# A change to a kernel

A Trainium2 kernel in raw Bass. Each change is traced through the code before it is run; then its result is given, and at the end why.

## The inputs

From the reference program:

~~~python
D_MODEL = 1024
BATCH = 1
SEQ = 1024
DEPTH = 1
DEC_BATCH = 8
DEC_SEQ = 1
PAST_LEN = 2048
PAGE_SIZE = 128
HEADS_A = 16
KV_HEADS_A = 4
GROUP_A = HEADS_A // KV_HEADS_A
HEAD_DIM_A = D_MODEL // HEADS_A
WINDOW = 128
HEADS_B = 4
DK_B = D_MODEL // 2 // HEADS_B
DV_B = D_MODEL // HEADS_B
GATE_RANK = 16
GATE_TEMP = 16.0
GLA_CHUNK = 64
PEER_HEADS = 8
N_KEYS = 128
N_EXPERTS = N_KEYS * N_KEYS
PEER_TOPK = 16
PEER_DKEY = 256
PEER_DHALF = PEER_DKEY // 2
PEER_BLOCK = 256
EPS = 1e-6
COLS = (HEADS_A * HEAD_DIM_A, KV_HEADS_A * HEAD_DIM_A, KV_HEADS_A * HEAD_DIM_A,
        HEADS_B * DK_B, HEADS_B * DK_B, HEADS_B * DV_B, HEADS_B * DV_B,
        GATE_RANK, D_MODEL, D_MODEL)
IN_COLS = sum(COLS)
kernel_name = "hybrid_swa_gla_peer_step"
_drawn_inputs = setup_inputs
def setup_inputs(seed: int = 0) -> dict:
    key = jax.random.key(seed)
    ks = jax.random.split(key, 20)
    f32 = jnp.float32
    nrm = lambda k, shape, scale: jax.random.normal(k, shape, f32) * scale
    return {
        "x_prompt": nrm(ks[0], (BATCH, SEQ, D_MODEL), 1.0),
        "x_sample": nrm(ks[1], (DEC_BATCH, DEC_SEQ, D_MODEL), 1.0),
        "cache_k_win": nrm(ks[2], (DEPTH, DEC_BATCH, WINDOW, KV_HEADS_A, HEAD_DIM_A), 1.0),
        "cache_v_win": nrm(ks[3], (DEPTH, DEC_BATCH, WINDOW, KV_HEADS_A, HEAD_DIM_A), 1.0),
        "state_gla": nrm(ks[4], (DEPTH, DEC_BATCH, HEADS_B, DK_B, DV_B), 1.0),
        "norm1_g": 1.0 + nrm(ks[5], (DEPTH, D_MODEL), 0.05),
        "w_in": nrm(ks[6], (DEPTH, D_MODEL, IN_COLS), D_MODEL ** -0.5),
        "w_gla_gate": nrm(ks[7], (DEPTH, GATE_RANK, HEADS_B * DK_B), GATE_RANK ** -0.5),
        "b_gla_gate": nrm(ks[8], (DEPTH, HEADS_B * DK_B), 0.1),
        "attn_sinks": nrm(ks[9], (DEPTH, HEADS_A), 0.5),
        "gla_norm_g": 1.0 + nrm(ks[10], (DEPTH, DV_B), 0.05),
        "w_out": nrm(ks[11], (DEPTH, D_MODEL, D_MODEL), D_MODEL ** -0.5),
        "norm2_g": 1.0 + nrm(ks[12], (DEPTH, D_MODEL), 0.05),
        "peer_wq": nrm(ks[13], (DEPTH, D_MODEL, PEER_HEADS * PEER_DKEY), D_MODEL ** -0.5),
        "peer_subkeys": nrm(ks[14], (DEPTH, PEER_HEADS, 2, N_KEYS, PEER_DHALF), PEER_DHALF ** -0.5),
        "peer_u": nrm(ks[15], (DEPTH, N_EXPERTS, D_MODEL), D_MODEL ** -0.5),
        "peer_v": nrm(ks[16], (DEPTH, N_EXPERTS, D_MODEL), 0.5),
        "final_norm_g": 1.0 + nrm(ks[17], (D_MODEL,), 0.05),
    }
def setup_inputs(seed=0):
    import zlib
    import numpy as np
    out = dict(_drawn_inputs(seed))
    spreads = {}
    factors = {}
    for name, (base, spread) in spreads.items():
        noise = np.random.default_rng([zlib.crc32(name.encode()), seed]).standard_normal(out[name].shape)
        drawn = base * np.exp(spread * noise) if base else spread * noise
        out[name] = __import__('jax').numpy.asarray(drawn.astype(out[name].dtype))
    for name, factor in factors.items():
        out[name] = (out[name] * factor).astype(out[name].dtype)
    return out
~~~

## The kernel

This version passes the check below. Parts that the changes do not touch are left out, as marked.

~~~python
import numpy as np
import concourse.bass as bass
from concourse import mybir
from contextlib import ExitStack
P = 128
D = 1024
KC = D // P
SEQ = 1024
NS = 8
TILES = SEQ // P
CH = (2, 2, 2, 2)
NCH = len(CH)
TM = max(CH)
# ... lines 14 to 18 left out
HB, DK, DV = 4, 128, 256
# ... lines 20 to 78 left out
SEG_GSIZE = [2 if i >= WHOLE else GROUP for i in range(len(SEGS))]
# ... lines 80 to 122 left out
        self.sem, self.keys, self.n = sem, {k: i + 1 for i, k in enumerate(keys)}, 0
    def at(self, key):
        return self.keys[key]
# ... lines 126 to 131 left out
def pair_jobs(c):
    return [(t, min(2, CH[c] - t), P) for t in range(0, CH[c], 2)] + ([(ST, 1, NS)] if c == SC else [])
def gla_units(c):
    return [(h, t, n) for h in range(HB) for t, n, R in pair_jobs(c) if R == P]
def ga_after(c, n):
    h, t, k = gla_units(c)[n]
    return h if t + k == CH[c] else None
def mixer_order(c):
    NQ = 4 * CH[c]
    at, A, B = [("at", n) for n in range(NQ + 2)], [("factors", n) for n in range(len(gla_units(c)))], [("gla", n) for n in range(len(gla_units(c)))]
    if c == SC:
        at = [at[0]] + [x for n in range(1, NQ + 2) for x in (at[n], ("sat", n - 1))]
# ... lines 144 to 150 stand in the diff
    s = c == SC
    tokens = lambda w: w + 6 * s
    out = [(("norm", i), 12) for i in range(2)]
# ... lines 154 to 160 stand in the diff
    out += [(("q", q), 12) for q in range(HC + 1)] + ([(("sr", g), 18) for g in range(4)] if s else [])
    out += [(("rt", i), 9) for i in range(12)]
    return out
def marks(c):
    if c == 0:
        return {k: 0 for k, _ in stages(c)}
    lo = 0 if c == 1 else SEG_STEP[SEG_OF[FIRST[c - 1]]] - MARGIN
# ... lines 168 to 176 left out
def windows():
    out = [[(0, SAMPLE_IN[i], None), (SAMPLE_OUT, QUADS, "S")] for i in range(2)]
    for i in range(2):
        taken = [(LOAD_AT[n], SEGS[j] != "S" and j < WHOLE - 2 and OUT_AT[j] + 1, j) for n, (j, k) in enumerate(LOADS) if n % 2 == i]
        out.append(sorted(between(taken) + copied(i)))
    for i in range(2):
        out.append(between([(ACC_AT[j], STORE_AT[j] + 1, j) for j in range(i, WHOLE, 2)]))
    return out
def copied(i):
    out = []
    for j in range(i, WHOLE, 2):
        if SEGS[j] != "S":
            loads = [LOAD_AT[n] for n, (k, _) in enumerate(LOADS) if n % 2 == i and k > j]
            out.append((SEG_STEP[j] + (AHEAD if j else LAG), min([SEG_DONE[j]] + loads) - AHEAD, ("n2", j)))
    return out
def between(taken):
    out = [(0, taken[0][0] - AHEAD, None)] if taken[0][0] > AHEAD else []
    for (_, end, j), (begin, _, _) in zip(taken, taken[1:]):
        if end and end + AHEAD < begin - AHEAD:
            out.append((end + AHEAD, begin - AHEAD, j))
    return out
WINDOWS = windows()
def ring_places():
    places, count, last_use = {}, [0] * (RING + EXTRA), [(-1, r) for r in range(RING + EXTRA)]
    opens, closes, order = {}, {}, []
    for q in range(QW + DRAIN):
        rows = [("u", 2 * q + j) for j in range(2)] if q < QW else []
        rows += [("v", 2 * at + j) for at in SUMS[q] if at < QW for j in range(2)]
        for x in rows:
            here = [r for r in range(RING)] + [RING + e for e in range(EXTRA) if any(lo <= q < hi for lo, hi, _ in WINDOWS[e])]
            r = min(here, key=lambda r: last_use[r])
            if r >= RING:
                lo, hi, why = next(w for w in WINDOWS[r - RING] if w[0] <= q < w[1])
# ... lines 210 to 215 left out
            order.append(r)
# ... lines 217 to 222 left out
BY_PE = {"norm": 2.0, "fm": 0.8, "va": 0.8, "at": 1.0, "gate": 2.0, "gla": 1.45, "sgla": 1.3, "rb": 0.0, "gb": 0.0, "mg": 0.0,
         "wo": 0.0, "n2": 0.5, "q": 1.2, "sr": 2.0, "rt": 2.0}
def rows_by_pe():
    rate = [1.0] * QUADS
    for c in range(1, NCH):
        last = None
# ... lines 229 to 237 left out
    for r in rate:
        debt += r
        rows.append(max(0, min(2, int(debt + 0.5))))
# ... lines 241 to 244 left out
    return SEGS[ITEMS[x][0]] == "S" or x % 2 < PE_ROWS[SUM_STEP[x // 2]]
PE_ENDS = [(lambda xs: (xs[0], xs[-1]))([x for x, (j, _) in enumerate(ITEMS) if j == i and by_pe(x)]) for i in range(len(SEGS))]
DVE_ROWS = [[x for x, (j, _) in enumerate(ITEMS) if j == i and not by_pe(x)] for i in range(len(SEGS))]
def unit_point(c, i):
    kind, u = UNITS[i]
    if c == SC and (kind, u) == ("rb", 0):
        return ("sgla", 0)
# ... lines 252 to 258 stand in the diff
    for c in range(NCH):
        NQ = 4 * CH[c]
        tm = lambda kind, u, eng: [((kind, c, u, p[0]), eng) for p in pair_jobs(c)]
        for t, _ in tiles_of(c):
            jobs += [(("nT", c, t, g), "dve") for g in range(2)]
        for b in range(FMB):
            jobs.append((("fm", c, b), "act"))
        jobs += tm("va", 0, "act")
        for what, n in mixer_order(c):
            if what == "at":
                if n < NQ:
                    jobs += [(("S", c, n, g), "dve") for g in range(2)]
                    if n % CH[c] == 0:
                        jobs += tm("vb", n // CH[c], "act")
                if n >= 2:
                    jobs.append((("O", c, n - 2), "dve"))
                if 1 <= n <= NQ:
                    jobs += [(("PT", c, n - 1, g), "act") for g in range(2)]
            if what == "sat":
                jobs += [(k, "sat") for k in {0: [("sS",)], 4: [("sPT",)], 6: [("sO",)], 8: [("sOt", 0), ("sOt", 1)]}.get(n, [])]
            if what == "between":
                if c == SC + 1:
                    jobs += [(("eT",), "dve"), (("gT",), "dve")]
                if c == NCH - 1:
                    jobs.append((("kwin",), "dve"))
            if (what, n) == ("gate", 0):
                jobs += [(("gate", c, h), "dve") for h in range(HB)]
                if c == SC:
# ... lines 287 to 299 stand in the diff
            jobs.append((("kSt",), "dve"))
            for b in range(NS + 1):
                if b < NS:
                    jobs += [(("vB", b, g), "dve") for g in range(2)]
                if b:
                    jobs += [(("ogS", b - 1, g), "dve") for g in range(2)]
        for kind in ("rb", "gb"):
            for u in range(4):
                jobs += tm(kind, u, "act")
        for t, _ in tiles_of(c):
            jobs += [(("uT", c, t, g), "act") for g in range(2)]
        for u in range(4):
            jobs += tm("wo", u, "dve")
        for t, _ in tiles_of(c):
            jobs += [(("n2T", c, t, g), "act") for g in range(2)]
        for q in range(HC + 1):
            jobs += [(("q", c, q), "act")] if q < HC else []
            jobs += [(("s", c, q - 1), "dve")] if q >= 1 else []
        if c == SC:
            jobs += [(("sR", g), "dve") for g in range(4)]
    return jobs
BANKS = 4
FIRST_BANKS = 6
def bank_turns(jobs):
    first = next(i for i, (key, _) in enumerate(jobs) if key == ("nT", 1, 0, 0))
    bank_of, before, last = {}, {}, {}
    for i, (key, _) in enumerate(jobs):
        b = i % FIRST_BANKS if i < first else (i - first) % BANKS
        bank_of[key], before[key], last[b] = b, last.get(b), key
    return bank_of, before, [last[b] for b in range(BANKS, FIRST_BANKS)]
def build(nc, a, o):
# ... lines 331 to 334 left out
    with ctx:
# ... lines 336 to 353 left out
        state = sb("state", [P, HB, DV])
        glag = sb("glag", [P, DV])
        scT = sb("scT", [P, 2, P])
        kdTok = sb("kdTok", [P, 2, P])
# ... lines 358 to 407 left out
        vog = vgb[:, :].rearrange("p (t d) -> p t d", t=TM + 1)
# ... lines 409 to 458 left out
        jobs = psum_jobs()
        full = Signal(sem("full"), [k for k, _ in jobs])
        evac = {e: Signal(sem(f"evac_{e}"), [k for k, who in jobs if who == e]) for e in ("act", "dve", "sat")}
        owner = dict(jobs)
        bank_of, bank_before, bank_last = bank_turns(jobs)
        def B(key):
            return bank[bank_of[key]]
        def room(pe, key):
            before = bank_before[key]
            if before is not None:
                pe.wait_ge(evac[owner[before]].sem, evac[owner[before]].at(before))
            return B(key)
        def emptied(eng, key):
            eng.wait_ge(evac[owner[key]].sem, evac[owner[key]].at(key))
        def filled(eng, key):
            eng.wait_ge(full.sem, full.at(key))
# ... lines 475 to 510 left out
        sc_ready = Signal(sem("sc_ready"), [(c, n, j) for c, n in gk for j in range(gla_units(c)[n][2])])
# ... lines 512 to 582 left out
        def pool_quad(pool, q):
# ... lines 584 to 586 left out
            for kind, x in rows:
# ... lines 588 to 613 left out
                if (kind, x) in OPENS:
# ... lines 615 to 617 left out
                    elif why == "S":
                        pool.wait_ge(d_hs, stored(SC))
                        pool.wait_ge(d_ns, stored(SC))
                        pool.wait_ge(full.sem, full.at(("n2T", SC, ST, 1)))
# ... lines 622 to 675 left out
        def sp_program(sp):
# ... lines 677 to 692 left out
            for c in CC:
                NG = len(gla_units(c))
                for i, (kind, u) in enumerate(UNITS):
# ... lines 696 to 698 left out
                    if n >= WR:
                        last = unit_end(c, i - WR) if i >= WR else unit_end(c - 1, NU + i - WR)
                        sp.wait_ge(full.sem, full.at(last))
# ... lines 702 to 716 left out
                    if c == SC and (kind, u) == ("vb", 3):
                        emptied(sp, ("va", c, 0, ST))
                        sp.wait_ge(full.sem, full.at(("sS",)))
# ... lines 720 to 723 left out
                    if (kind, u) == ("rb", 1) and c == SC:
                        emptied(sp, ("st", c, NG - 1, gla_units(c)[-1][2] - 1))
                        sp.wait_ge(full.sem, full.at(("st", c, NG - 1, gla_units(c)[-1][2] - 1)))
                        for b in range(NS):
                            if b >= S0:
                                quads(MARKS[c][("sgla", b - S0 + 1)])
                                sp.wait_ge(full.sem, full.at(("ogS", b - S0, 1)))
# ... lines 731 to 747 left out
                    if (kind, u) == ("wo", 0):
# ... lines 749 to 752 left out
                        if c == SC:
                            sp.dma_start(vog[0:NS, ST, :], a["xs"]).then_inc(d_r[c], 16)
                        sp.dma_start(g2b, a["g2"].partition_broadcast(P)).then_inc(d_g2, 16)
                    if (kind, u) == ("wq", 1) and c < NCH - 1:
# ... lines 757 to 759 left out
                        sp.dma_start(o["h"][rows, :].rearrange("(t p) d -> p t d", p=P), vog[:, 0:CH[c], :]).then_inc(d_hs, 16)
                        if c == SC:
                            sp.dma_start(o["h"][SEQ:SEQ + NS, :], vog[0:NS, ST, :]).then_inc(d_hs, 16)
# ... lines 763 to 767 left out
                    if (kind, u) == ("wq", 2) and c + 1 < NCH:
                        sp.wait_ge(d_ns, stored(c))
                        sp.wait_ge(full.sem, full.at(("n2T", c, tiles_of(c)[-1][0], 1)))
# ... lines 771 to 778 left out
        def pe_quad(pe, q):
            mm = nc.tensor.matmul
# ... lines 781 to 802 left out
        def pe_sample_attention(pe, i):
            mm, tr = nc.tensor.matmul, nc.tensor.transpose
            if i == 0:
# ... lines 806 to 812 left out
                last.then_inc(full.sem, full.did(("sS",)))
            if i == 4:
                pe.wait_ge(smx.sem, smx.at("p"))
                tr(room(pe, ("sPT",))[:, 0:P], Ps, ident).then_inc(full.sem, full.did(("sPT",)))
            if i == 6:
# ... lines 818 to 824 left out
                last.then_inc(full.sem, full.did(("sO",)))
            if i == 8:
                emptied(pe, ("sO",))
                for g in range(2):
# ... lines 829 to 831 left out
                    last.then_inc(full.sem, full.did(("sOt", g)))
        def pe_sample_gla(pe, beside):
            mm, tr = nc.tensor.matmul, nc.tensor.transpose
# ... lines 835 to 837 left out
            last.then_inc(full.sem, full.did(("kSt",)))
            emptied(pe, ("vb", SC, 3, ST))
            pe.wait_ge(fmz, 1)
            for b in range(NS + 1):
                beside("sgla", b)
                if b < NS:
                    for g in range(2):
                        ps = room(pe, ("vB", b, g))
                        mm(ps[:, :], ident[0:NS, b:b + 1].broadcast_to((NS, P)), vog[0:NS, ST, g * 512:(g + 1) * 512], start=True, stop=True)\
                            .then_inc(full.sem, full.did(("vB", b, g)))
                if b:
                    pe.wait_ge(s0n.sem, s0n.at(b - 1))
                    for g in range(2):
# ... lines 851 to 854 left out
                        last.then_inc(full.sem, full.did(("ogS", b - 1, g)))
        def pe_program(pe):
            mm, tr = nc.tensor.matmul, nc.tensor.transpose
# ... lines 858 to 866 left out
            def token_major(c, kind, u, p):
# ... lines 868 to 875 left out
                last.then_inc(full.sem, full.did(key))
            def unit(c, kind, u):
                weights(c, kind, u)
                for p in pair_jobs(c):
                    token_major(c, kind, u, p)
            def turn(key, t, R, g):
# ... lines 882 to 885 left out
                last.then_inc(full.sem, full.did(key))
            pe.wait_ge(d_cst, 32)
            for c in CC:
                CT, NQ = CH[c] * P, 4 * CH[c]
                wide = CT + (NS if c == SC else 0)
                _, _, E, Qd, E0, _ = recurrence_room(c)
                def beside(*point):
                    if c:
                        quads(MARKS[c][point])
# ... lines 895 to 901 left out
                for b in range(FMB):
# ... lines 903 to 912 left out
                    last.then_inc(full.sem, full.did(("fm", c, b)))
# ... lines 914 to 916 left out
                def attention(n):
                    beside("at", n, 0)
                    if n < NQ:
# ... lines 920 to 922 left out
                        for g in range(2):
                            ps = room(pe, ("S", c, n, g))
                            for i in range(2):
                                last = mm(ps[:, i * 256:(i + 1) * 256], qaT[lo:lo + 64, 4 * Q + 2 * g + i, t * P:(t + 1) * P],
                                          kaT[lo:lo + 64, Q, t * P:(t + 2) * P], start=True, stop=True)
                            last.then_inc(full.sem, full.did(("S", c, n, g)))
                        if n % CH[c] == 0:
                            unit(c, "vb", n // CH[c])
                    if n >= 2:
                        m = n - 2
                        t, q = m // 4, m % 4
                        if m == 0:
                            emptied(pe, ("va", c, 0, pair_jobs(c)[-1][0]))
                        emptied(pe, ("PT", c, m, 1))
                        ps = room(pe, ("O", c, m))
                        for i in range(4):
                            for kb in range(2):
                                j = (2 * (i % 2) + kb) * P
                                last = mm(ps[:, i * HD:(i + 1) * HD], PT[:, m % 2, i // 2, j:j + P], va[:, t + kb, q * HD:(q + 1) * HD],
                                          start=(kb == 0), stop=(kb == 1))
                        last.then_inc(full.sem, full.did(("O", c, m)))
                    beside("at", n, 1)
                    if 1 <= n <= NQ:
                        m = n - 1
                        pe.wait_ge(p_ready.sem, p_ready.at((c, m)))
                        for g in range(2):
# ... lines 949 to 953 left out
                            last.then_inc(full.sem, full.did(("PT", c, m, g)))
                def between():
                    if c == SC + 1:
                        pe.wait_ge(routed.sem, routed.at(SC))
                        tr(room(pe, ("eT",))[:, 0:NS], eidS, ident[0:NS, 0:NS]).then_inc(full.sem, full.did(("eT",)))
                        tr(room(pe, ("gT",))[:, 0:NS], gateS, ident[0:NS, 0:NS]).then_inc(full.sem, full.did(("gT",)))
                    if c == NCH - 1:
# ... lines 961 to 963 left out
                        last.then_inc(full.sem, full.did(("kwin",)))
                def gate_scores():
                    beside("gate", 0)
                    pe.wait_ge(d_par, 96)
                    emptied(pe, ("fm", c, 18))
                    for h in range(HB):
                        ps = room(pe, ("gate", c, h))
                        mm(ps[:, 0:CT], wg[:, h * DK:(h + 1) * DK], zbT[:, 0:CT], start=True, stop=True)\
                            .then_inc(full.sem, full.did(("gate", c, h)))
                    if c == SC:
                        ps = room(pe, ("gateS",))
# ... lines 975 to 985 stand in the diff
                        tok = slice((t0 + j) * P, (t0 + j + 1) * P)
                        for g in range(2):
                            ps = room(pe, ("L", c, n, j, g))
                            for i in range(4):
                                l = 4 * g + i
                                kk, qq = (E[:, l, col], Qd[:, 1 + l, col]) if l < LV else (kbT[:, h, tok], qbT[:, h, tok])
                                last = mm(ps[:, i * P:(i + 1) * P], kk, qq, start=True, stop=True)
                            last.then_inc(full.sem, full.did(("L", c, n, j, g)))
                    ps = room(pe, ("kdT", c, n))
                    for j in range(nt):
                        last = tr(ps[:, j * P:(j + 1) * P], E[:, 7, j * P:(j + 1) * P], ident)
# ... lines 997 to 1018 stand in the diff
                    if what == "sat":
                        pe_sample_attention(pe, n)
                    if what == "between":
                        between()
                    if (what, n) == ("gate", 0):
                        gate_scores()
                    if what == "gla":
                        recurrence(n)
                    if what == "ga":
                        unit(c, "ga", n)
                if c == SC:
                    pe_sample_gla(pe, beside)
                for kind in ("rb", "gb"):
                    for u in range(4):
                        beside(kind, u)
                        unit(c, kind, u)
# ... lines 1035 to 1039 left out
                for t, R in tiles_of(c):
                    emptied(pe, ("uT", c, t, 1))
                for u in range(4):
                    beside("wo", u)
                    unit(c, "wo", u)
# ... lines 1045 to 1050 left out
                for t, R in tiles_of(c):
                    emptied(pe, ("n2T", c, t, 1))
                pe.wait_ge(d_keys, 16 * (c + 1))
                for q in range(HC + 1):
                    beside("q", q)
                    if q < HC:
# ... lines 1057 to 1059 left out
                        for k in range(KC):
                            last = mm(ps[:, 0:wide], w[:, k, (q % 2) * P:(q % 2 + 1) * P], nT[:, k, 0:wide], start=(k == 0), stop=(k == KC - 1))
                        last.then_inc(full.sem, full.did(("q", c, q)))
                    if q >= 1:
                        m = q - 1
                        emptied(pe, ("q", c, m))
                        ps = room(pe, ("s", c, m))
                        for t in range(CH[c]):
                            last = mm(ps[:, t * P:(t + 1) * P], qh[:, m % 2, t * P:(t + 1) * P], keysT[:, m, :], start=True, stop=True)
                        last.then_inc(full.sem, full.did(("s", c, m)))
                if c == SC:
                    for g in range(4):
                        ps = room(pe, ("sR", g))
                        for i in range(4):
                            last = mm(ps[0:NS, i * P:(i + 1) * P], qSs[:, 4 * g + i, :], keysT[:, 4 * g + i, :], start=True, stop=True)
                        last.then_inc(full.sem, full.did(("sR", g)))
# ... lines 1076 to 1078 left out
        def act_quad(act, q):
            A = nc.scalar.activation
            for i, s in enumerate(SEGS):
                if SEG_STEP[i] == q and s != "S":
# ... lines 1083 to 1094 left out
                    A(n2p[:, :], n2, ACT.Copy).then_inc(n2_in.sem, n2_in.did(i))
            for m, (at, x) in GROUP_STEP.items():
                if at + 1 == q:
# ... lines 1098 to 1100 left out
                    A(ag[:, m % 2, 0:width], dg[:, m % 2, 0:width], ACT.Gelu).then_inc(gelu_done, 1)
            for x in [2 * at + j for at in SUMS[q + 1] for j in range(2)]:
# ... lines 1103 to 1109 left out
                A(diag[:, n % DIAGS, :], ident, ACT.Copy, scale=wgt[:, m % 2, at:at + 1]).then_inc(diag_ready, 1)
            for i, s in enumerate(SEGS):
                if SEG_DONE[i] + 1 == q:
# ... lines 1113 to 1119 left out
                    A(fs[0:R, i % 2, 1:2], fs[0:R, i % 2, 0:1], ACT.Sqrt, scale=1.0 / D, bias=epst[0:R, 0:1]).then_inc(y_rms, 1)
        def act_program(act):
            A = nc.scalar.activation
# ... lines 1123 to 1127 left out
            def copy(dst, key, src, scale=1.0):
                A(dst, src, ACT.Copy, scale=scale).then_inc(evac["act"].sem, evac["act"].did(key))
            def norm_stats(c, i, src):
# ... lines 1131 to 1133 left out
                A(rs1[:, :], st1[:, :], ACT.Sqrt, scale=1.0 / D, bias=epst[:, 0:1]).then_inc(ss1.sem, ss1.did((c, i)))
# ... lines 1135 to 1139 left out
            def sigmoid(kind, c, u, p):
                p0, n, R = p
                key = (kind, c, u, p0)
                ps = filled(act, key)
                s = gate_used[key]
                if s >= 2:
                    act.wait_ge(sig_used.sem, sig_used.at(gates_k[s - 2]))
                A(sig[0:R, s % 2, 0:n, :], ps[0:R, 0:n * UC].rearrange("p (i c) -> p i c", i=n), ACT.Silu if kind == "rb" else ACT.Sigmoid)\
                    .then_inc(sig_ready.sem, sig_ready.did(key))
                act.wait_ge(sig_ready.sem, sig_ready.at(key))
                act.sem_inc(evac["act"].sem, evac["act"].did(key))
            def route_exp(c, t, R):
                act.wait_ge(sv_ready.sem, sv_ready.at((c, t)))
                x = gateS if R == NS else gate[:, slot_of(c, t), :]
                A(x, x, ACT.Exp).then_inc(ex_ready.sem, ex_ready.did((c, t)))
            act.wait_ge(init, 1)
            A(smS[:, 0:1], epst[:, :], ACT.Sqrt)
            for c in CC:
# ... lines 1158 to 1160 left out
                def beside(*point):
                    if c:
                        quads(MARKS[c][point])
# ... lines 1164 to 1167 left out
                else:
                    act.wait_ge(squares, 1)
                    A(rs1[:, :], st1[:, :], ACT.Sqrt, scale=1.0 / D, bias=epst[:, 0:1]).then_inc(ss1.sem, ss1.did((0, 0)))
# ... lines 1171 to 1203 left out
                def vb(u):
                    for p0, n, R in pair_jobs(c):
# ... lines 1206 to 1209 left out
                        copy(vog[0:R, p0:p0 + n, u * UC:(u + 1) * UC], key, ps[0:R, 0:n * UC].rearrange("p (i c) -> p i c", i=n))
                if c:
                    act.wait_ge(routed.sem, routed.at(c - 1))
                def attention(n):
# ... lines 1214 to 1217 left out
                    if n < NQ:
# ... lines 1219 to 1221 left out
                        for i in range(4):
                            A(Pb[:, n % 2, i, :], Pb[:, n % 2, i, :], ACT.Exp, bias=nm[:, s, i:i + 1], accum_out=rsum[:, s, i:i + 1])
                        A(esink[:, s, :], sk[:, s, :], ACT.Exp)
                        act.drain()
                        act.sem_inc(p_ready.sem, p_ready.did((c, n)))
                    if n >= 1:
                        for g in range(2):
                            key = ("PT", c, n - 1, g)
                            if n >= 3:
                                act.wait_ge(full.sem, full.at(("O", c, n - 3)))
                            ps = filled(act, key)
                            copy(PT[:, (n - 1) % 2, g, :], key, ps[:, :])
                def sample_softmax():
                    act.wait_ge(smx.sem, smx.at("nm"))
                    A(Ps, Ps, ACT.Exp, bias=smS[:, 1:2], accum_out=smS[:, 3:4])
                    A(smS[:, 4:5], smS[:, 2:3], ACT.Exp)
                    act.drain()
                    act.sem_inc(smp.sem, smp.did("p"))
                def gate_scores():
                    beside("gate", 1)
                    act.wait_ge(y_ready.sem, y_ready.at(c))
                    A(Tt[:, :, 0:CT], Y[:, :, 0:CT], ACT.Abs)
                    if c == SC:
                        act.wait_ge(aS_in, 1)
                        A(tS[:, :, :], yS[:, :, :], ACT.Abs)
                    act.drain()
                    A(Tt[:, :, 0:CT], Tt[:, :, 0:CT], ACT.Exp, scale=-1.0)
                    if c == SC:
                        A(tS[:, :, :], tS[:, :, :], ACT.Exp, scale=-1.0)
                    act.drain()
                    A(Tt[:, :, 0:CT], Tt[:, :, 0:CT], ACT.Ln, bias=1.0).then_inc(t_ready.sem, t_ready.did(c))
                    if c == SC:
                        A(tS[:, :, :], tS[:, :, :], ACT.Ln, bias=1.0).then_inc(aS_out, 1)
                        act.wait_ge(aS_in, 2)
                        A(aS[:, :, :], yS[:, :, :], ACT.Exp, scale=1.0 / GATE_TEMP)
                def decays(n):
                    h, t0, nt = units[n]
                    act.wait_ge(d_ready.sem, d_ready.at((c, n)))
                    if n == 0:
                        act.drain()
                    A(E0[n % 2][:, 0:nt * P], bT[:, h, t0 * P:(t0 + nt) * P], ACT.Exp, scale=1.0 / GATE_TEMP)
                    A(E[:, :, 0:nt * P], E[:, :, 0:nt * P], ACT.Exp, scale=1.0 / GATE_TEMP)
                    act.drain()
                    act.sem_inc(e_ready.sem, e_ready.did((c, n)))
                def recurrence(n):
                    h, t0, nt = units[n]
# ... lines 1268 to 1273 stand in the diff
                    if n:
                        act.wait_ge(full.sem, full.at(("st", c, n - 1, units[n - 1][2] - 1)))
                    copy(kdTok[:, 0:nt, :], key, ps[:, 0:nt * P].rearrange("p (j c) -> p j c", j=nt))
                    beside("gla", n, 3)
                    for j in range(nt):
                        key = ("og", c, n, j)
                        ps = filled(act, key)
                        act.wait_ge(full.sem, full.at(("st", c, n, j)))
                        copy(vog[:, t0 + j, h * DV:(h + 1) * DV], key, ps[:, 0:DV])
# ... lines 1283 to 1291 stand in the diff
                    if (what, n) == ("sat", 3):
                        sample_softmax()
                    if (what, n) == ("gate", 0):
                        gate_scores()
                    if (what, n) == ("gate", 1) and together(c):
                        decays(0)
                    if what == "gla":
                        recurrence(n)
                    if what == "ga":
                        for p in pair_jobs(c):
                            sigmoid("ga", c, n, p)
                if c == SC:
                    act.drain()
                    for b in range(NS):
                        beside("sgla", b)
                        act.wait_ge(d_s0[b % S0], 16 * (b // S0 + 1))
                        for h in range(HB):
                            A(s0[b % S0][:, h, :], s0[b % S0][:, h, :], ACT.Copy, scale=aS[:, h, b:b + 1])
# ... lines 1310 to 1314 left out
                emptied(act, ("st", c, NG - 1, units[-1][2] - 1))
                act.drain()
                for t, R in tiles_of(c):
                    for h in range(HB):
                        A(Pbb[0:R, h * DV:(h + 1) * DV], vog[0:R, t, h * DV:(h + 1) * DV], ACT.Square, accum_out=stO[0:R, t, h:h + 1])
                    act.drain()
                A(rsO[:, :, :], stO[:, :, :], ACT.Sqrt, scale=1.0 / DV, bias=epst[:, 0:1]).then_inc(ssO.sem, ssO.did(c))
                for kind in ("rb", "gb"):
                    for u in range(4):
                        beside(kind, u)
                        for p in pair_jobs(c):
                            sigmoid(kind, c, u, p)
# ... lines 1327 to 1332 left out
                norm_stats(c, 1, vog)
# ... lines 1334 to 1337 left out
                for q in range(HC):
                    beside("q", q)
                    ps = filled(act, ("q", c, q))
                    if q >= 2:
                        act.wait_ge(full.sem, full.at(("s", c, q - 2)))
                    if c == SC:
                        A(qSs[:, q, :], ps[:, CT:CT + NS], ACT.Copy)
# ... lines 1345 to 1352 left out
        def dve_quad(dve, q):
# ... lines 1354 to 1402 left out
            for x in [2 * at + j for at in SUMS[q] for j in range(2)]:
# ... lines 1404 to 1406 left out
                m, before, at = group_of(i, k), DVE_ROWS[i].index(x), k % SEG_GSIZE[i]
# ... lines 1408 to 1548 left out
        def dve_sample_gla(dve, beside, gate_a):
# ... lines 1550 to 1555 left out
            for b in range(NS + 1):
# ... lines 1557 to 1559 left out
                if b < NS:
                    dve.wait_ge(s0a.sem, s0a.at(b))
                    for g in range(2):
                        key = ("vB", b, g)
                        ps = filled(dve, key)
                        for i in range(2):
                            h = 2 * g + i
                            s = s0[b % S0][:, h, :]
                            last = v.scalar_tensor_tensor(s, ps[:, i * DV:(i + 1) * DV], fmS[:, 14 + h, b:b + 1], s, ALU.mult, ALU.add)
# ... lines 1569 to 1578 left out
            v.tensor_copy(vog[0:NS, ST, :], ogS).then_inc(og_ready, 1)
# ... lines 1580 to 1598 left out
        def dve_program(dve):
# ... lines 1600 to 1613 left out
            for c in CC:
# ... lines 1615 to 1617 left out
                def beside(*point):
                    if c:
                        quads(MARKS[c][point])
# ... lines 1621 to 1675 left out
                def attention(n):
                    beside("at", n, 0)
                    if n < NQ:
                        t, q, s = n // 4, n % 4, n % 4
                        for g in range(2):
                            key = ("S", c, n, g)
                            ps = filled(dve, key)
                            if g == 0 and n >= 2:
                                dve.wait_ge(full.sem, full.at(("PT", c, n - 2, 1)))
# ... lines 1685 to 1714 left out
                def between():
# ... lines 1716 to 1754 left out
                def differences(n):
                    h, t0, nt = units[n]
                    b = bT[:, h, t0 * P:(t0 + nt) * P]
                    for l in range(LV):
                        m = (P // 2) >> l
                        e = E[:, l, 0:nt * P].rearrange("p (n two m) -> p n two m", two=2, m=m)
                        bb = b.rearrange("p (n two m) -> p n two m", two=2, m=m)
                        edge = bb[:, :, 0, m - 1:m].broadcast_to((P, nt * P // (2 * m), m))
                        STT(e[:, :, 1, :], bb[:, :, 1, :], 1.0, edge, ALU.mult, ALU.subtract)
                        STT(e[:, :, 0, :], edge, 1.0, bb[:, :, 0, :], ALU.mult, ALU.subtract)
                    b2 = b.rearrange("p (j t) -> p j t", j=nt)
                    TT(E[:, 7, 0:nt * P].rearrange("p (j t) -> p j t", j=nt), b2[:, :, P - 1:P].broadcast_to((P, nt, P)), b2, ALU.subtract)
                    dve.drain()
                    dve.sem_inc(d_ready.sem, d_ready.did((c, n)))
                def gate_a(n):
                    if n >= 0 and ga_after(c, n) is not None:
                        branch_gate(ga_after(c, n))
                def branch_gate(u):
                    for p0, np_, R in pair_jobs(c):
                        key = ("ga", c, u, p0)
# ... lines 1775 to 1777 left out
                def factors(n):
                    h, t0, nt = units[n]
                    w = nt * P
                    beside("gla", n, 0)
                    dve.wait_ge(e_ready.sem, e_ready.at((c, n)))
                    if n:
                        dve.wait_ge(full.sem, full.at(("og", c, n - 1, units[n - 1][2] - 1)))
                    qb = qbT[:, h:h + 1, t0 * P:t0 * P + w]
                    STT(Qd[:, 1:8, 0:w], E[:, 0:7, 0:w], 1.0, qb.broadcast_to((P, 7, w)), ALU.mult, ALU.mult)
                    TT(Qd[:, 0:1, 0:w], E0[n % 2][:, 0:w].rearrange("p (o t) -> p o t", o=1), qb, ALU.mult)
                    dve.drain()
                    kb = kbT[:, h:h + 1, t0 * P:t0 * P + w]
# ... lines 1790 to 1795 stand in the diff
                            key = ("L", c, n, j, g)
                            ps = filled(dve, key)
                            done(TT(M1[:, 4 * g:4 * g + 4, :], ps[:, :].rearrange("p (l t) -> p l t", l=4), masks[:, 4 * g:4 * g + 4, :],
                                    ALU.mult), key)
                        dve.drain()
# ... lines 1801 to 1812 stand in the diff
                        differences(n + 1)
                    beside("gla", n, 5)
                for what, n in mixer_order(c):
                    if what == "at":
                        attention(n)
                    if what == "between":
                        between()
                    if (what, n) == ("gate", 0):
# ... lines 1821 to 1825 left out
                    if what == "gla":
                        recurrence(n)
                    if what == "ga":
# ... lines 1829 to 1832 left out
                if c != SC and not together(c):
                    gate_a(NG - 1)
                if c == SC:
                    dve_sample_gla(dve, beside, lambda: gate_a(NG - 1))
# ... lines 1837 to 1840 left out
                for u in range(4):
                    beside(*(("rb", u + 1) if u < 3 else ("gb", 0)))
                    for p0, n, R in pair_jobs(c):
                        key = ("rb", c, u, p0)
                        x = vog[0:R, p0:p0 + n, u * UC:(u + 1) * UC]
# ... lines 1846 to 1850 left out
                        STT(x, x, 1.0, glag[0:R, :].rearrange("p (i d) -> p i d", i=1).broadcast_to((R, n, DV)), ALU.mult, ALU.mult)
                dve.drain()
                for u in range(4):
                    beside(*(("gb", u + 1) if u < 3 else ("mg", 0)))
                    for p0, n, R in pair_jobs(c):
                        key = ("gb", c, u, p0)
                        dve.wait_ge(sig_ready.sem, sig_ready.at(key))
                        x = vog[0:R, p0:p0 + n, u * UC:(u + 1) * UC]
# ... lines 1859 to 1865 left out
                for u in range(4):
                    beside(*(("wo", u + 1) if u < 3 else ("n2", 0)))
                    for p0, n, R in pair_jobs(c):
# ... lines 1869 to 1940 left out
    at = HA * HD
# ... lines 1942 to 1986 left out
~~~

## The check

Each version is built for the chip and then run in the instruction-level simulator with its race detector on. The run must end, and the outputs must be finite and agree with the reference within bounds. A version can fail by a data race, a semaphore race, a deadlock, NaN or inf, wrong values, a read of memory that it has not written, or a refusal by the build. The simulator fills memory that was never written with NaN and refuses most reads of bytes that still belong to an earlier tile.

## Change 1, to the kernel above

~~~diff
--- before.py
+++ after.py
@@ -144,7 +144,7 @@
     if c or CH[c] != 2:
         return at + [("between", 0), ("gate", 0), ("gate", 1)] + [x for pair in zip(A, B) for x in pair]
     return [("gate", 0), at[0], at[1], ("gate", 1), at[2], A[0], at[3], B[0], at[4], A[1], at[5], B[1], at[6], A[2], at[7], B[2],
-            A[3], at[8], B[3], at[9]] + [("ga", u) for u in range(4)] + [("between", 0)]
+            A[3], at[8], ("ga", 0), B[3], at[9]] + [("ga", u) for u in range(1, 4)] + [("between", 0)]
 def together(c):
     return ("between", 0) == mixer_order(c)[-1]
 def stages(c):
@@ -154,7 +154,7 @@
     out += [(("fm", b), 13 if c == SC + 1 else 10) for b in range(FMB)] + [(("va", 0), tokens(10))]
     out += [(("at", n, i), (tokens(10) if i == 0 and n % CH[c] == 0 else 10) + 3 * s) for n in range(4 * CH[c] + 2) for i in range(2)]
     out += [(("gate", i), 13) for i in range(3)]
-    out += [(("gla", n, i), tokens(10) if i == 4 and ga_after(c, n) is not None else 10) for n in range(len(gla_units(c))) for i in range(6)]
+    out += [(("gla", n, i), tokens(10) if i == 0 and ga_after(c, n) is not None else 10) for n in range(len(gla_units(c))) for i in range(6)]
     out += [(("sgla", b), 14) for b in range(NS + 1)] if s else []
     out += [(("rb", u), tokens(13)) for u in range(4)] + [(("gb", u), tokens(13)) for u in range(4)] + [(("mg", 0), 10)]
     out += [(("wo", u), tokens(13)) for u in range(4)] + [(("n2", i), 10) for i in range(2)]
@@ -252,7 +252,7 @@
     if kind == "vb":
         return ("at", CH[c] * u, 0)
     if kind == "ga":
-        return ("gla", next(n for n in range(len(gla_units(c))) if ga_after(c, n) == u), 5)
+        return ("gla", next(n for n in range(len(gla_units(c))) if ga_after(c, n) == u), 0)
     return {"fm": ("fm", 2 * u), "wq": ("q", 2 * u)}.get(kind, (kind, u))
 def psum_jobs():
     jobs = []
@@ -287,13 +287,13 @@
                     jobs.append((("gateS",), "dve"))
             if what == "gla":
                 h, t0, nt = gla_units(c)[n]
+                if ga_after(c, n) is not None and not together(c):
+                    jobs += tm("ga", ga_after(c, n), "act")
                 for j in range(nt):
                     jobs += [(("L", c, n, j, g), "dve") for g in range(2)]
-                jobs += [(("kdT", c, n), "act")]
-                for j in range(nt):
-                    jobs += [(("og", c, n, j), "act"), (("st", c, n, j), "dve")]
-                if ga_after(c, n) is not None and not together(c):
-                    jobs += tm("ga", ga_after(c, n), "act")
+                jobs += [(("kdT", c, n), "act"), (("og", c, n, 0), "act")]
+                jobs += [(("st", c, n, j), "dve") for j in range(nt)]
+                jobs += [(("og", c, n, j), "act") for j in range(1, nt)]
             if what == "ga":
                 jobs += tm("ga", n, "act")
         if c == SC:
@@ -975,11 +975,13 @@
                         for h in range(HB):
                             last = mm(ps[:, h * NS:(h + 1) * NS], wg[:, h * DK:(h + 1) * DK], fmS[0:RANK, 18, :], start=True, stop=True)
                         last.then_inc(full.sem, full.did(("gateS",)))
-                before = []
+                newest = {}
                 def recurrence(n):
                     h, t0, nt = gla_units(c)[n]
                     emptied(pe, ("vb", c, h if together(c) else 3, pair_jobs(c)[-1][0]))
                     beside("gla", n, 0)
+                    if ga_after(c, n) is not None and not together(c):
+                        unit(c, "ga", ga_after(c, n))
                     pe.wait_ge(k_ready.sem, k_ready.at((c, n)))
                     for j in range(nt):
                         col = slice(j * P, (j + 1) * P)
@@ -997,22 +999,23 @@
                     last.then_inc(full.sem, full.did(("kdT", c, n)))
                     beside("gla", n, 2)
                     emptied(pe, ("kdT", c, n))
-                    for j in range(nt):
-                        v = vog[:, t0 + j, h * DV:(h + 1) * DV]
+                    def output(j, last):
                         ps = room(pe, ("og", c, n, j))
                         pe.wait_ge(sc_ready.sem, sc_ready.at((c, n, j)))
-                        mm(ps[:, 0:DV], scT[:, j, :], v, start=True, stop=False)
-                        if before:
-                            emptied(pe, ("st", *before[-1]))
-                        before.append((c, n, j))
+                        mm(ps[:, 0:DV], scT[:, j, :], vog[:, t0 + j, h * DV:(h + 1) * DV], start=True, stop=False)
+                        if last is not None:
+                            emptied(pe, ("st", *last))
                         mm(ps[:, 0:DV], Qd[:, 0, j * P:(j + 1) * P], state[:, h, :], start=False, stop=True)\
                             .then_inc(full.sem, full.did(("og", c, n, j)))
+                    output(0, newest.get(h))
+                    for j in range(nt):
                         ps = room(pe, ("st", c, n, j))
-                        mm(ps[:, 0:DV], kdTok[:, j, :], v, start=True, stop=True)\
+                        mm(ps[:, 0:DV], kdTok[:, j, :], vog[:, t0 + j, h * DV:(h + 1) * DV], start=True, stop=True)\
                             .then_inc(full.sem, full.did(("st", c, n, j)))
-                    if ga_after(c, n) is not None and not together(c):
-                        beside("gla", n, 4)
-                        unit(c, "ga", ga_after(c, n))
+                    beside("gla", n, 3)
+                    for j in range(1, nt):
+                        output(j, (c, n, j - 1))
+                    newest[h] = (c, n, nt - 1)
                 for what, n in mixer_order(c):
                     if what == "at":
                         attention(n)
@@ -1268,6 +1271,10 @@
                     if n == 0 and not together(c):
                         beside("gla", 0, 0)
                         decays(0)
+                    if ga_after(c, n) is not None and not together(c):
+                        beside("gla", n, 0)
+                        for p in pair_jobs(c):
+                            sigmoid("ga", c, ga_after(c, n), p)
                     beside("gla", n, 2)
                     key = ("kdT", c, n)
                     ps = filled(act, key)
@@ -1283,9 +1290,6 @@
                     beside("gla", n, 5)
                     if n + 1 < NG:
                         decays(n + 1)
-                    if ga_after(c, n) is not None and not together(c):
-                        for p in pair_jobs(c):
-                            sigmoid("ga", c, ga_after(c, n), p)
                 for what, n in mixer_order(c):
                     if what == "at" and n <= NQ:
                         attention(n)
@@ -1790,6 +1794,8 @@
                     STT(E[:, :, 0:w], E[:, :, 0:w], 1.0, kb.broadcast_to((P, 8, w)), ALU.mult, ALU.mult).then_inc(k_ready.sem, k_ready.did((c, n)))
                 def recurrence(n):
                     h, t0, nt = units[n]
+                    if not together(c):
+                        gate_a(n - 1)
                     for j in range(nt):
                         beside("gla", n, 1 + j)
                         for g in range(2):
@@ -1801,12 +1807,13 @@
                         v.tensor_reduce(scT[:, j, :], M1.rearrange("p l t -> p t l"), axis=AX.X, op=ALU.add)\
                             .then_inc(sc_ready.sem, sc_ready.did((c, n, j)))
                         dve.drain()
-                    if not together(c):
-                        gate_a(n - 1)
                     for j in range(nt):
-                        beside("gla", n, 3 + j)
+                        if j:
+                            beside("gla", n, 2 + nt)
                         key = ("st", c, n, j)
                         ps = filled(dve, key)
+                        if j:
+                            dve.wait_ge(full.sem, full.at(("og", c, n, j)))
                         done(STT(state[:, h, :], state[:, h, :], E0[n % 2][:, j * P + P - 1:j * P + P], ps[:, 0:DV], ALU.mult, ALU.add), key)
                         dve.drain()
                     if n + 1 < NG:
~~~

### Trace

1. Hunks in order.
 - `mixer_order`: for the together chunk, `("ga", 0)` moves between `at[8]` and `B[3]`.
 - `stages`: the larger cost moves from `gla` point 4 to point 0.
 - `unit_point`: a `ga` weight unit moves from `("gla", n, 5)` to `("gla", n, 0)`.
 - `psum_jobs`: `ga` comes before `L`, and the tail becomes `kdT, og0, st0, st1, og1`.
 - PE: `before` becomes `newest` per head, `unit(c,"ga",..)` goes first, and the output matmuls go into `output(j, last)`.
 - Act: the `ga` sigmoid moves to the start of `recurrence`.
 - DVE: `gate_a(n - 1)` moves before the `L` loop. The point before st0 is dropped, and a wait on `og` is added before the state update for j=1.

2. Counts. CH is 2 everywhere, so `pair_jobs` gives (0,2,P), plus (ST,1,NS) in SC. `gla_units` gives four units (h,0,2), and `ga_after(c,n)` = n. The first line of the `mixer_order` hunk returns early for c>0, so only chunk 0 is together, and every later chunk takes the interleaved branch.

3. Does PE issue in the order of `full`'s keys? For c>0, n=1, PE emits ga(1), L(0,0), L(0,1), L(1,0), L(1,1), kdT, og0, st0, st1, og1. `psum_jobs` lists exactly this. In SC both list ga p0=0 and then ST. In chunk 0 the `ga` branch of both loops walks the same `mixer_order`. The sequences agree.

4. Evacuation order. Act's keys for one unit are ga, kdT, og0, og1. Act runs the sigmoid, the kdT copy, and og for j=0,1. DVE's keys are the four L, then st0 and st1, in program order. Both match.

5. PSUM rooms with four banks. og0 takes the bank of L(0,1), st0 that of L(1,0), st1 that of L(1,1), og1 that of kdT, and ga(n+1) that of og0. Each `room` waits for that predecessor's evacuation. L(1,1) is evacuated by DVE ahead of any st, and kdT is emptied before og0. og1 keeps its bank between its `start=True` and `stop=True` matmuls, with no other matmul between them, so its written bits are not cleared by another group.

6. State. Is `state[:, h, :]` right for og1? og1's second matmul waits for `emptied st0`, so it sees the state after block 0. Can DVE overwrite it with st1 before og1 has read it? st1 is now before og1, so `filled` st1 proves nothing, but the added `dve.wait_ge(full.sem, full.at(("og", c, n, j)))` does. For j=0, og0 precedes st0 in `full`, and matmuls complete in program order by the Trainium skill's TensorE page, so `filled` st0 covers og0.

7. The removed wait across heads. og0 of n=1 used to wait for st(0,1), which belongs to head 0. For c>0, head 1's state was last written by DVE in the previous chunk. PE has since waited `k_ready(c,1)` and `sc_ready(c,1,0)`, both issued by DVE after that update and its `dve.drain()`. `newest.get(h)` is None in each chunk, which is harmless.

8. Overwriting v. Act's og0 copy lands in `vog[:, t0, h..]`, whose readers are og0 and st0; it waits for st0. The og1 copy waits for og1, which comes after st1. og1 reads `vog[:, t0+1]`, which the og0 copy does not touch.

9. Other waits that took st(last) to mean the unit was done.
 - Within the recurrence `kdTok` is read only by st, so act's wait on st(n-1,1) suffices.
 - `scT` and `Qd`: `factors(n)` waits for og(n-1,1), and DVE writes `scT` later.
 - `differences(n+1)` rewrites E after DVE has seen st1, hence L and kdT completed.
 - SP at `("rb", 1)` waits for `emptied` st(NG-1,1). DVE raises that after waiting for og1, so Qd and state reads are over.
 - Act's final `emptied` st wait is covered the same way.

10. Can the sigmoid slots deadlock? In SC each u uses both `sig` slots, so the sigmoid ga(n) waits for `sig_used` of ga(n-1). DVE gives that in `gate_a(n - 1)`, after `factors(n)`. `factors(n)` needs `e_ready(n)`, which act gave at the end of recurrence(n-1), and og(n-1,1), which PE issued before ga(n). `decays(n)` needed `differences(n)`, after st1. No edge returns to ga(n). At n=0 `gate_a(-1)` does nothing; the last gate is at `gate_a(NG - 1)` or inside the sample part.

11. og1 and st1 as a cycle: PE og1 waits for the st0 evacuation, and DVE does st0 without waiting for og1. DVE then runs quads to point 4 (`2 + nt`), and PE runs to point 3 before og1 and to `(n+1, 0)` after it. PE meets no wait on DVE's st1 in between: `emptied vb` is old. DVE's own chain reaches 4, st1, 5 and `(n+1,0)` before its `e_ready` wait. Act at point 3 needs og1 afterwards, which needs only st0. Points stay monotone on each engine: PE 0,..,2,3; act 0,2,3,5; DVE 0,1,2,4,5. The bodies of the quads are partly left out, but no printed wait closes a cycle.

12. Weights. UNITS order is not altered: ga stays after vb and before rb. PE consumes ga(n) at point 0, and `unit_point` says 0. SP therefore runs fewer quads before the load than it did. `("gla", n, 0)` is a valid key.

13. Chunk 0. ga 0 gates the first column block, from q=0. Its O results are m=0 and m=4, written by DVE in `at` 2 and 6, before the new place after `at[8]`. u=1..3 remain after `at[9]`, which produces m=7. vb 3 is issued at `at[6]`, so ga 0 still follows it. Act's chain is PT7, sigmoid ga0, recurrence(3); DVE's is O6, gate, recurrence(3); PE's is O6, PT7, ga0, L. No cycle. Whether `recurrence_room(0)` overlaps `sig`, and what DVE's `ga` branch does beyond gating, stands in left-out lines; the verdict rests on the printed ones.

14. No operand changes engine or memory, and no space is added. The riskiest access is DVE's write of `state[:, h, :]` for st1 against og1's read, closed by the new wait on `og`. Next is SP's reuse after the last st, closed through that same wait. The forecast is a pass, with doubt left for the unseen chunk 0 room and quads.

Verdict before the run: it passes the check (chance of passing: 83 in 100).

### Result

The version passed the check. It also gave the right result on a Trainium2 chip.

## Why change 1 passed

A near version deadlocked:

~~~text
DeadlockException: Deadlock detected!
simulate(): machine quiescent with 43 timeline(s) still parked — deadlock:
  core 0 I-11740: parked on SemWait { wait: SyncWait { sync_type: semaphore, id: 101, ant_name: Some("evac_act"), wait_mode: sem_ge_imm, wait_value: Some(227), wait_reg: None }, receive_overhead_ns: 29 }
  core 0 I-16929: parked on SemWait { wait: SyncWait { sync_type: semaphore, id: 154, ant_name: Some("sig_used"), wait_mode: sem_ge_imm, wait_value: Some(25), wait_reg: None }, receive_overhead_ns: 8 }
[cut]
~~~

From that version to this one:

~~~diff
--- before.py
+++ after.py
@@ -1795,4 +1795,6 @@
                 def recurrence(n):
                     h, t0, nt = units[n]
+                    if not together(c):
+                        gate_a(n - 1)
                     for j in range(nt):
                         beside("gla", n, 1 + j)
@@ -1806,6 +1808,4 @@
                             .then_inc(sc_ready.sem, sc_ready.did((c, n, j)))
                         dve.drain()
-                    if not together(c):
-                        gate_a(n - 1)
                     for j in range(nt):
                         if j:
~~~

The tightest place is the recycling of `sig` slots and PSUM banks in chunk SC. `pair_jobs` gives each `ga` unit two jobs there, so the two `sig` slots are both taken by one unit, and the sigmoid of ga(n) waits through `gates_k[s - 2]` for DVE's use of ga(n-1).

PE now issues both ga(n) jobs before `L`. With four banks, L(n,1,0) takes the bank of the first ga(n) job, and `room` waits for act to evacuate it. Act raises `evac_act` only after the sigmoid.

In the near version `gate_a(n - 1)` stood after the `L` loop. DVE needed L(n,1,0), PE needed the evacuation of ga(n), and act needed `sig_used` of ga(n-1), which only the later `gate_a` gives. This fits the two waits printed, on `evac_act` 227 and `sig_used` 25; likely they are PE and act, since the message names neither engine nor job.

Here `gate_a(n - 1)` precedes the loop, so DVE frees the slot without any `L` of unit n. The rule comes from the code: `room`, `sigmoid` and `bank_turns`. The separate risk, st1 overwriting `state` while og1 reads it, is closed by `dve.wait_ge(full.sem, full.at(("og", c, n, j)))`; removing that wait was not run.

The trace in hindsight. The forecast was right. Step 10 decided it: it found that in SC ga(n) waits for ga(n-1), and that `gate_a(n - 1)` now depends on nothing after ga(n). Step 5 recounted the banks of the tail but left out that L(1,0) in SC, and L(1,1) in the other later chunks, reuses a ga bank. That is the edge that closed the near version's cycle, so the old position of `gate_a` was never tested. Step 12 on SP's quads and step 13 on `recurrence_room(0)` and DVE's `ga` branch rested on left-out lines. The result settles those doubts for the runs made.

To carry over. When a matmul group whose evacuation waits for a two-slot buffer moves ahead of other PSUM jobs, check in the chunk with two jobs per unit that the slot's consumer does not first need a job that reuses the group's bank.
